# A change to a kernel

A Trainium2 kernel in raw Bass. Each change is traced through the code before it is run; then its result is given, and at the end why.

## The inputs

From the reference program:

~~~python
D_MODEL = 1024
BATCH = 1
SEQ = 256
DEPTH = 2
DEC_BATCH = 8
DEC_SEQ = 1
PAST_LEN = 2048
PAGE_SIZE = 128
D_MIX = D_MODEL
C_CONV = 3 * D_MIX // 8
C_POOL = D_MIX // 4
C_ATT = D_MIX - C_CONV - C_POOL
HEAD_DIM = 64
N_HEADS = C_ATT // HEAD_DIM
CONV_W = 31
POOL_WINDOWS = (2, 4, 8, 16)
N_POOL_GROUPS = 4
POOL_GC = C_POOL // N_POOL_GROUPS
POOL_BUF = 15
DILATIONS = (1, 4, 16)
KEYS_PER_PATTERN = 128
N_PAT = 3
SEG = KEYS_PER_PATTERN + 1
MAX_WINDOW = 2048
ROPE_THETA = 10000.0
EPS = 1e-6
Q_BLOCK = 64
D_IN = 3 * C_CONV + 2 * C_POOL + 4 * C_ATT
kernel_name = "hymba_conv_pool_dilated_decoder_step"
_drawn_inputs = setup_inputs
def setup_inputs(seed: int = 0) -> dict:
    key = jax.random.key(seed)
    ks = jax.random.split(key, 20)
    f32 = jnp.float32
    win_buf = min(MAX_WINDOW, PAST_LEN)
    n = lambda i, shape, s: s * jax.random.normal(ks[i], shape, f32)
    return {
        "x_prompt": n(0, (BATCH, SEQ, D_MODEL), 1.0),
        "x_sample": n(1, (DEC_BATCH, DEC_SEQ, D_MODEL), 1.0),
        "state_conv": n(2, (DEPTH, DEC_BATCH, CONV_W - 1, C_CONV), 0.5),
        "state_pool": n(3, (DEPTH, DEC_BATCH, POOL_BUF, C_POOL), 0.6),
        "cache_k_win": n(4, (DEPTH, DEC_BATCH, win_buf, N_HEADS, HEAD_DIM), 1.0),
        "cache_v_win": n(5, (DEPTH, DEC_BATCH, win_buf, N_HEADS, HEAD_DIM), 0.6),
        "norm_g": 1.0 + n(6, (DEPTH, D_MODEL), 0.05),
        "w_in": n(7, (DEPTH, D_MODEL, D_IN), D_MODEL ** -0.5),
        "conv_w": n(8, (DEPTH, CONV_W, C_CONV), CONV_W ** -0.5),
        "conv_b": n(9, (DEPTH, C_CONV), 0.02),
        "ln_g": 1.0 + n(10, (DEPTH, C_CONV), 0.05),
        "ln_b": n(11, (DEPTH, C_CONV), 0.02),
        "pool_w": n(12, (DEPTH, N_POOL_GROUPS, POOL_GC, POOL_GC), POOL_GC ** -0.5),
        "pool_scale": 1.0 + n(13, (DEPTH, C_POOL), 0.1),
        "q_norm_g": 1.0 + n(14, (DEPTH, HEAD_DIM), 0.05),
        "k_norm_g": 1.0 + n(15, (DEPTH, HEAD_DIM), 0.05),
        "w_out": n(16, (DEPTH, D_MIX, D_MODEL), 0.5 * D_MIX ** -0.5),
    }
def setup_inputs(seed=0):
    import zlib
    import numpy as np
    out = dict(_drawn_inputs(seed))
    spreads = {}
    factors = {'conv_b': 8.0, 'ln_g': 6.088, 'ln_b': 8.0, 'pool_scale': 3.163, 'q_norm_g': 21.592}
    for name, (base, spread) in spreads.items():
        noise = np.random.default_rng([zlib.crc32(name.encode()), seed]).standard_normal(out[name].shape)
        drawn = base * np.exp(spread * noise) if base else spread * noise
        out[name] = __import__('jax').numpy.asarray(drawn.astype(out[name].dtype))
    for name, factor in factors.items():
        out[name] = (out[name] * factor).astype(out[name].dtype)
    return out
~~~

## The kernel

This version passes the check below. Parts that the changes do not touch are left out, as marked.

~~~python
from contextlib import ExitStack
import numpy as np
import concourse.bass as bass
from concourse import mybir
F32 = mybir.dt.float32
ALU = mybir.AluOpType
ACT = mybir.ActivationFunctionType
AX = mybir.AxisListType
P = 128
DEPTH, D_MODEL, SEQ, NS, PAST = 2, 1024, 256, 8, 2048
C_CONV, C_POOL, C_ATT, HD = 384, 256, 384, 64
NH = C_ATT // HD
CONV_W, POOL_BUF, POOL_WINDOWS = 31, 15, (2, 4, 8, 16)
DILATIONS, KEYS = (1, 4, 16), 128
EPS = 1e-6
D_IN = 3 * C_CONV + 2 * C_POOL + 4 * C_ATT
T = SEQ + NS
KD = D_MODEL // P
CT, PT_, AT = C_CONV // P, C_POOL // P, C_ATT // P
TAIL = CONV_W - 1
PER_S = P // NS
PAIRS = NS // 2
SAMPLE_ORDER = [s + PAIRS * e for s in range(PAIRS) for e in range(2)]
SCALE = float(HD) ** -0.5
MASKED = -1e30
GATHER = []
# ... lines 27 to 31 left out
SLOTS = sum(g[2] for g in GATHER)
NEW = SLOTS
SCORE_CUTS = [(a, a + 4) for a in range(0, SLOTS, 4)]
COL = {}
_c = 0
for _n, _w in (("a_val", C_CONV), ("a_glu", C_CONV), ("a_gate", C_CONV), ("b_val", C_POOL), ("b_gate", C_POOL),
               ("q", C_ATT), ("k", C_ATT), ("v", C_ATT), ("c_gate", C_ATT)):
    COL[_n] = _c
    _c += _w
ROW_CW = 0
ROW_PS = CONV_W * CT
HALVED = ROW_PS + PT_
ROW_CB = HALVED
ROW_LG = ROW_CB + CT
ROW_LB = ROW_LG + CT
ROW_NG = ROW_LB + CT
ROW_QN = ROW_NG + KD
ROW_KN = ROW_QN + 1
ROWS = ROW_KN + 1
PROJ = []
# ... lines 52 to 54 left out
PROJ += [("q", t, "w1", t * P) for t in range(AT)]
PROJ += [("k", t, "w1", C_ATT + t * P) for t in range(AT)]
PROJ += [("v", t, "w1", 2 * C_ATT + t * P) for t in range(AT)]
PROJ += [("c_gate", t, "w0", 2 * C_POOL + t * P) for t in range(AT)]
PROJ += [("b_val", t, "w0", t * P) for t in range(PT_)]
PROJ += [("b_gate", t, "w0", C_POOL + t * P) for t in range(PT_)]
NPROJ = len(PROJ)
PIDX = {(g, t): n for n, (g, t, _, _) in enumerate(PROJ)}
GATES = [(g, t) for g, t, _, _ in PROJ if g in ("a_glu", "a_gate", "c_gate", "b_gate")]
GATE_USED = {"a_glu": "u_ok", "c_gate": "sig_c_ok", "a_gate": "sig_a_ok", "b_gate": "sig_b_ok"}
NGATES = len(GATES)
TANH_SET, LOG_SET = "exp_and_others", "natural_log_exp_and_others"
RING = 3
NRING = NPROJ + KD
assert NRING % RING == 0
CONV_TAPS = CONV_W * CT
# ... lines 71 to 73 left out
SV_CUTS = [(0, 8), (8, 16), (16, SLOTS + 1)]
# ... lines 75 to 87 left out
}
def taps_of(counts, done):
    left, out = list(counts), []
    while sum(left):
        t = max(range(CT), key=lambda i: (left[i] > 0, not (out and out[-1][1] == i), left[i]))
        out.append((done[t], t))
        done[t] += 1
        left[t] -= 1
    return out
SCHEDULE = ["par", "rms"]
TAPS = []
_done = [0] * CT
for _n in range(NPROJ):
    SCHEDULE.append(("proj", _n))
    _steps = list(_behind.get(_n, []))
    if PROJ[_n][0] in ("a_glu", "a_gate", "c_gate", "b_gate"):
        _at = [i for i, _s in enumerate(_steps) if _s[0] == "score"]
        _steps.insert(_at[0] + 1 if _at else 0, ("gate", _n))
    SCHEDULE += _steps
    if _n in _taps:
        _new = taps_of(_taps[_n], _done)
        SCHEDULE.append(("conv", len(TAPS), len(TAPS) + len(_new)))
        TAPS += _new
assert _done == [CONV_W] * CT, _done
SCHEDULE += [("wout", m) for m in range(KD)]
TR = {}
for _s in SCHEDULE:
    if _s in ("par", "st0", "st1", "qb", "kb", "vb", "conv_p", "conv_s", "pool_ps", "spT") or \
            (isinstance(_s, tuple) and _s[0] in ("vtok", "ktok", "probT")):
        TR[_s] = len(TR)
NTR = len(TR)
ST = {}
for _s in SCHEDULE:
    if _s in ("rms", "ln1", "ln2") or (isinstance(_s, tuple) and _s[0] == "norm"):
        ST[_s] = len(ST)
NST = len(ST)
NRT = 2 * AT + PT_
TABLE_BEFORE = {("proj", 0): TANH_SET, ("norm", 0): LOG_SET, ("proj", PIDX[("c_gate", 0)]): TANH_SET,
                "ln2": LOG_SET, ("proj", PIDX[("b_gate", 0)]): TANH_SET, ("wout", 0): LOG_SET}
assert set(TABLE_BEFORE) <= set(SCHEDULE)
ACT_SCHEDULE = [_s for _s in SCHEDULE if _s != "ln2"]
ACT_SCHEDULE.insert(ACT_SCHEDULE.index(("proj", PIDX[("b_gate", 0)])), "ln2")
HALF_ROWS, PIECE_ROWS = 1008, 3
HALVES = [(kind, s, h) for kind in ("k", "v") for s in range(NS) for h in range(2)]
BULK_DMAS = DEPTH * len(HALVES) + 2
XROUNDS = 5
def sample_rows(s):
    first = 2 * PER_S * (s // 2) + s % 2
    return slice(first, first + 2 * PER_S - 1, 2)
def multiplicity(off):
    return sum((off >= 0) & (off % d == 0) & (off <= d * KEYS) for d in DILATIONS)
def constants():
    f = np.float32
    half = HD // 2
    inv = np.power(f(10000.0), -np.arange(half, dtype=f) / f(half)).astype(f)
    pos = np.concatenate([np.arange(SEQ), np.full(NS, PAST)]).astype(f)
    ang = (pos[None, :] * inv[:, None]).astype(f)
    part = np.arange(P)
    cos, sin = np.cos(ang)[part % half].astype(f), np.sin(ang)[part % half].astype(f)
    ident = np.eye(P, dtype=f)
    heads = (part[:, None] // HD == part[None, :] // HD).astype(f)
    rot = np.zeros((P, P), f)
    for m in range(P):
        rot[m + half if m % HD < half else m - half, m] = -1.0 if m % HD < half else 1.0
    def log_of(c):
        return np.where(c > 0, np.log(np.maximum(c, 1)), MASKED).astype(f)
    i, j = part[:, None], np.arange(SEQ)[None, :]
    bias = np.concatenate([log_of(multiplicity(i - j[:, :P])), log_of(multiplicity(P + i - j))], axis=1)
    sample, a = 2 * (part // (2 * PER_S)) + part % 2, part[:, None] % (2 * PER_S) // 2
# ... lines 157 to 171 left out
    return at, np.ascontiguousarray(np.concatenate(list(parts.values()), axis=1))
def trunk_program(nc, ins, const, const_at, outs):
    (y_prompt, y_sample, o_conv_p, o_pool_p, o_k_p, o_v_p, o_conv_s, o_pool_s, o_k_s, o_v_s) = outs
    with ExitStack() as ctx:
        def sb(name, shape):
            return ctx.enter_context(nc.sbuf_tensor(name, shape, F32))
        def bank(name):
            return ctx.enter_context(nc.psum_tensor(name, [P, 512], F32))
        def sem(name):
            return ctx.enter_context(nc.semaphore(name))
        cst = sb("cst", [P, const.shape[1]])
        C = {name: cst[:, a:b] for name, (a, b) in const_at.items()}
        ones = sb("ones", [P, P])
        w0 = sb("w0", [P, KD, 3 * C_CONV])
        w1 = sb("w1", [P, KD, 3 * C_ATT])
        wbuf = {"w0": w0, "w1": w1}
        kv = sb("kv", [P, SLOTS, C_ATT])
        x_tok = kv[:, :, :].rearrange("p a b -> p (a b)")
        xT = sb("xT", [P, KD, T])
# ... lines 191 to 206 left out
        vT = sb("vT", [P, AT, T])
        v_tok = sb("v_tok", [P, 2, C_ATT])
        k_tok = sb("k_tok", [P, 2, C_ATT])
        qb = sb("qb", [P, C_ATT])
        kvb = sb("kvb", [P, 2, C_ATT])
        rep = sb("rep", [P, AT, P])
        prod = flat[:, 0:C_ATT]
        ssc = sb("ssc", [P, SLOTS + 1, NH])
        spr = sb("spr", [P, SLOTS + 1, NH])
        spm = sb("spm", [P, (SLOTS + 1) * NH, NS])
        spsum = sb("spsum", [P, NH * NS])
        srl = sb("srl", [NH * NS, 1])
        so = sb("so", [P, C_ATT])
        mx = sb("mx", [P, 4, 32])
        mx2 = sb("mx2", [P, 2])
# ... lines 222 to 244 left out
        ps = bank("ps")
        prt = bank("prt")
        psc = bank("psc")
        ptr = bank("ptr")
        po = bank("po")
        per = {}
        S = {}
        for name, n in dict(
                par_in=10 * 16, st_in=2 * 16, pw_in=4 * 16, q_in=16, v_w_in=16, b_in=16, c_in=16,
                a_val_in=16, a_gate_in=16, a_in=16, wo_in=16, k_in=3 * NS * 16, v_in=3 * NS * 16,
                v_out=16, k_out=16, new_out=4 * 16, tail_out=4 * 16, state_out=2 * 16,
                pj_full=NRING, pj_free0=NRING // RING, pj_free1=NRING // RING, pj_free2=NRING // RING,
                tr_full=NTR, tr_free=NTR, st_full=NST, st_free=NST, rt_full=NRT, rt_free=NRT,
                sc_full=NH + 1, sc_free=NH + 1, o_full=NH, o_free=AT,
                xsq=KD, r_h_ok=1, h_ok=KD, qk_raw=2 * AT, qk_r=2 * AT, qk_ok=2 * AT,
                v_raw=AT, rep_ok=3, sig_ok=NGATES, u_ok=CT, sig_c_ok=AT, sig_a_ok=CT, sig_b_ok=PT_,
                nmax_ok=NH, p_raw=NH, p_ok=NH, kprod_ok=len(SCORE_CUTS), ks_used=len(SCORE_CUTS), ssub=1, sexp=1, spm_ok=1, so_ok=1,
                conv_ok=CONV_TAPS, yc_ok=1,
                ysq=1, rstd_ok=1, z_ok=1, ztanh=1, b_val_ok=PT_, pd_ok=1,
                mix_a=1, mix_b=PT_, mix_c=AT, mix_s=1, xT_ok=KD).items():
            S[name] = sem(name)
            per[name] = n
        early_in, const_in, x_in = sem("early_in"), sem("const_in"), sem("x_in")
        squared, diagonal_ok = sem("squared"), sem("diagonal_ok")
        bulk_out, y_out = sem("bulk_out"), sem("y_out")
        zeroed, x_turned, x_copied = sem("zeroed"), sem("x_turned"), sem("x_copied")
        y_turned, y_copied = sem("y_turned"), sem("y_copied")
        dve_done = sem("dve_done")
        block = ctx.enter_context(nc.Block())
        START = ("pj_free0", "pj_free1", "pj_free2", "tr_free", "rt_free", "sc_free", "o_free")
        first = {name: 1 for name in START}
        def nth(l, name, n):
            return l * per[name] + n + first.get(name, 0)
        cache = {"k": ins["cache_k_win"], "v": ins["cache_v_win"]}
        @block.sync
        def _(sp):
            def one(name, l):
                return ins[name][bass.ds(l, 1)]
            def gather(kind, l, name, used=None):
                at = 0
                for lo, d, n in GATHER:
                    if used is not None:
                        last = next(i for i, (a, b) in enumerate(SCORE_CUTS) if b >= at + n)
                        sp.wait_ge(S[used], nth(l, used, last + 1))
                    for s in SAMPLE_ORDER:
                        rows = one(f"cache_{kind}_win", l)[:, s, lo:lo + d * n * PER_S]
                        rows = rows.rearrange("o (a b e) h d -> (o a) b e (h d)", a=PER_S, e=d)[:, :, 0, :]
                        sp.dma_start(kv[sample_rows(s), at:at + n, :], rows).then_inc(S[name], 16)
                    at += n
            def weights(l, buf, at, w_name, c0, n, name):
                sp.dma_start(buf[:, :, at:at + n],
                             one(w_name, l)[:, :, c0:c0 + n].rearrange("o (k p) n -> p (o k) n", p=P))\
                    .then_inc(S[name], 16)
            def params(l):
                sp.wait_ge(S["tr_full"], nth(l - 1, "tr_full", TR["par"] + 1))
                for r0, name, pat in ((ROW_CW, "conv_w", "o w (t c) -> (o w t) c"), (ROW_CB, "conv_b", "o (t c) -> (o t) c"),
                                      (ROW_LG, "ln_g", "o (t c) -> (o t) c"), (ROW_LB, "ln_b", "o (t c) -> (o t) c"),
                                      (ROW_PS, "pool_scale", "o (t c) -> (o t) c"), (ROW_NG, "norm_g", "o (t c) -> (o t) c")):
                    src = one(name, l).rearrange(pat, c=P)
                    sp.dma_start(prow[r0:r0 + src.shape[0], :], src).then_inc(S["par_in"], 16)
                for r0, name in ((ROW_QN, "q_norm_g"), (ROW_KN, "k_norm_g")):
                    for h in range(2):
                        sp.dma_start(prow[r0:r0 + 1, h * HD:(h + 1) * HD], one(name, l)).then_inc(S["par_in"], 16)
            def states(l):
                sp.wait_ge(S["tr_full"], nth(l - 1, "tr_full", TR["st1"] + 1))
                sp.dma_start(st_conv[:, :, :], one("state_conv", l).rearrange("o (r s) w c -> (o s w) r c", r=2)
                             ).then_inc(S["st_in"], 16)
                sp.dma_start(st_pool[:, :], one("state_pool", l).rearrange("o s w c -> (o s w) c")).then_inc(S["st_in"], 16)
            early = const_at["eps"][1]
            sp.dma_start(x_tok[:, 0:2 * D_MODEL].rearrange("p (r d) -> p r d", r=2),
                         ins["x_prompt"].rearrange("b (r p) d -> p (b r) d", p=P)).then_inc(x_in, 16)
            sp.dma_start(x_tok[0:NS, 2 * D_MODEL:3 * D_MODEL],
                         ins["x_sample"].rearrange("s t d -> (s t) d")).then_inc(x_in, 16)
            sp.dma_start(cst[:, 0:early], const[:, 0:early]).then_inc(early_in, 16)
            weights(0, w0, 0, "w_in", COL["a_val"], 2 * C_CONV, "a_val_in")
            sp.dma_start(cst[:, early:], const[:, early:]).then_inc(const_in, 16)
            for l in range(DEPTH):
                if l > 0:
                    sp.wait_ge(S["pj_full"], nth(l - 1, "pj_full", NPROJ))
                    weights(l, w0, 0, "w_in", COL["a_val"], 3 * C_CONV, "a_in")
                else:
                    weights(l, w0, 2 * C_CONV, "w_in", COL["a_gate"], C_CONV, "a_gate_in")
                sp.wait_ge(zeroed, 1)
                if l > 0:
                    sp.wait_ge(S["rt_full"], nth(l, "rt_full", 0))
                for g in range(len(POOL_WINDOWS)):
                    r = 64 * (g % 2)
                    sp.dma_start(pw[r:r + 64, g // 2, r:r + 64], one("pool_w", l)[:, g].rearrange("o c d -> (o c) d"))\
                        .then_inc(S["pw_in"], 16)
                sp.wait_ge(x_copied, XROUNDS)
                if l > 0:
                    sp.wait_ge(S["sc_full"], nth(l - 1, "sc_full", NH + 1))
                gather("k", l, "k_in")
                sp.wait_ge(S["pj_full"], nth(l, "pj_full", PIDX[("a_gate", CT - 1)] + 1))
                weights(l, w0, 0, "w_in", COL["b_val"], 2 * C_POOL, "b_in")
                gather("v", l, "v_in", "ks_used")
                for name, out, keep in (("state_conv", o_conv_s, TAIL - 1), ("state_pool", o_pool_s, POOL_BUF - 1)):
                    sp.dma_start(out[bass.ds(l, 1), :, 0:keep].rearrange("o s w c -> (o s) (w c)"),
                                 one(name, l)[:, :, 1:keep + 1].rearrange("o s w c -> (o s) (w c)"))\
                        .then_inc(S["state_out"], 16)
                if l < DEPTH - 1:
                    params(l + 1)
                    states(l + 1)
            for r in range(2):
                sp.wait_ge(y_copied, 2 * r + 2)
                sp.dma_start(y_prompt.rearrange("b (r p) d -> r p (b d)", p=P)[r], x_tok[:, r * D_MODEL:(r + 1) * D_MODEL]).then_inc(y_out, 16)
            sp.wait_ge(y_copied, XROUNDS)
            sp.dma_start(y_sample.rearrange("s t d -> (s t) d"), x_tok[0:NS, 2 * D_MODEL:3 * D_MODEL]).then_inc(y_out, 16)
            sp.wait_ge(bulk_out, 16 * BULK_DMAS)
            for name in ("v_out", "k_out", "new_out", "tail_out", "state_out"):
                sp.wait_ge(S[name], DEPTH * per[name])
            sp.wait_ge(y_out, 48)
        @block.gpsimd
        def _(pool):
            for name in START:
                pool.sem_inc(S[name], 1)
            pool.wait_ge(S["a_gate_in"], 16)
            for l in reversed(range(DEPTH)):
                for kind, s, h in HALVES:
                    cache, out = (ins["cache_k_win"], o_k_s) if kind == "k" else (ins["cache_v_win"], o_v_s)
                    a, b = h * HALF_ROWS, (h + 1) * HALF_ROWS
                    dst = out[l, s, a:b].rearrange("(c e r) h d -> c e (r h d)", c=16, r=PIECE_ROWS)
                    src = cache[l, s, a + 1:b + 1].rearrange("(c e r) h d -> c e (r h d)", c=16, r=PIECE_ROWS)
                    pool.dma_start(dst, src, max_dma_last_dim=PIECE_ROWS * C_ATT * 4).then_inc(bulk_out, 16)
            for cache, out in ((ins["cache_k_win"], o_k_s), (ins["cache_v_win"], o_v_s)):
                pool.dma_start(out.rearrange("l s t h d -> (l s) (t h d)")[:, 2 * HALF_ROWS * C_ATT:(PAST - 1) * C_ATT],
                               cache.rearrange("l s t h d -> (l s) (t h d)")[:, (2 * HALF_ROWS + 1) * C_ATT:]).then_inc(bulk_out, 16)
        @block.tensor
        def _(pe):
            def turn(out, in_, rows):
                return nc.tensor.transpose(out, in_, C["ident"][0:rows, 0:rows])
            pe.wait_ge(early_in, 16)
            pe.wait_ge(x_in, 32)
            for u in range(XROUNDS):
                if u >= 2:
                    pe.wait_ge(x_copied, u - 1)
                out = (psc, po)[u % 2]
                if u < 4:
                    r, k0 = u // 2, 4 * (u % 2)
                    for k in range(4):
                        col = r * D_MODEL + (k0 + k) * P
                        last = turn(out[:, k * P:(k + 1) * P], x_tok[:, col:col + P], P)
                else:
                    for k in range(KD):
                        col = 2 * D_MODEL + k * P
                        last = turn(out[:, k * NS:(k + 1) * NS], x_tok[0:NS, col:col + P], NS)
                last.then_inc(x_turned, 1)
            def sum_squares(k):
                return nc.tensor.matmul(ps[:, 0:T], ones[:, :], hT[:, k, :], start=(k == 0), stop=(k == KD - 1))
            pe.wait_ge(diagonal_ok, 1)
            nc.tensor.matmul(ps[:, 0:P], ones[:, :], diagonal[:, 0:P], start=True, stop=True)
            nc.tensor.matmul(ps[:, P:SEQ], ones[:, :], diagonal[:, P:SEQ], start=True, stop=True)
            nc.tensor.matmul(ps[:, SEQ:T], ones[0:NS, :], diagonal[0:NS, SEQ:T], start=True, stop=True).then_inc(S["st_full"], 1)
            for l in range(DEPTH):
                def tr_use(step):
                    pe.wait_ge(S["tr_free"], nth(l, "tr_free", TR[step]))
                for step in SCHEDULE:
                    kind = step[0] if isinstance(step, tuple) else step
                    if kind == "par":
                        pe.wait_ge(S["par_in"], nth(l, "par_in", per["par_in"]))
# ... lines 405 to 414 left out
                    elif kind == "st1":
# ... lines 416 to 420 left out
                        last.then_inc(S["tr_full"], 1)
                    elif kind == "proj":
                        n = step[1]
                        group, t, buf, col = PROJ[n]
                        if t == 0:
                            if group[0] == "a":
                                if l == 0 and group != "a_glu":
                                    pe.wait_ge(S[f"{group}_in"], 16)
                                else:
                                    pe.wait_ge(S["a_in"], 16 * l)
                            elif group == "v":
# ... lines 432 to 443 left out
                    elif kind == "norm":
                        i = step[1]
                        if l == 0 and i == 0:
                            pe.wait_ge(const_in, 16)
                        pe.wait_ge(S["qk_raw"], nth(l, "qk_raw", i + 1))
# ... lines 449 to 452 left out
                    elif kind in ("vtok", "ktok"):
                        j = step[1]
                        if kind == "vtok":
                            pe.wait_ge(S["v_raw"], nth(l, "v_raw", AT))
                        else:
                            pe.wait_ge(S["qk_ok"], nth(l, "qk_ok", 2 * AT))
                        tr_use(step)
                        for t in range(AT):
                            src = vT[:, t, j * P:(j + 1) * P] if kind == "vtok" else qk[:, AT + t, j * P:(j + 1) * P]
                            last = turn(ptr[:, t * P:(t + 1) * P], src, P)
                        last.then_inc(S["tr_full"], 1)
# ... lines 464 to 498 left out
                    elif kind == "spv":
# ... lines 500 to 505 left out
                        for j in range(a, b):
                            v = kv[:, j, :] if j < NEW else kvb[:, 1, :]
                            nc.tensor.matmul(psc[0:NH * NS, 0:C_ATT], spm[:, j * NH:(j + 1) * NH, :].rearrange("p h s -> p (h s)"), v,
                                             start=(j == 0), stop=(j == SLOTS))
                        if b == SLOTS + 1:
                            nc.tensor.matmul(psc[0:NH * NS, C_ATT:C_ATT + 1], spsum[:, :], ones[:, 0:1], start=True, stop=True)\
                                .then_inc(S["sc_full"], 1)
                    elif kind == "spT":
# ... lines 514 to 549 left out
                    elif kind == "ln2":
# ... lines 551 to 554 left out
                        last.then_inc(S["st_full"], 1)
                    elif kind == "wout":
                        m = step[1]
                        n = NPROJ + m
# ... lines 559 to 561 left out
                        for k in range(KD):
                            if m == 0 and k == 0:
                                pe.wait_ge(S["mix_a"], nth(l, "mix_a", 1))
                            if m == 0 and k == CT + PT_:
                                pe.wait_ge(S["mix_c"], nth(l, "mix_c", AT))
                                pe.wait_ge(S["mix_s"], nth(l, "mix_s", 1))
                            if m == 0 and k == CT:
                                pe.wait_ge(S["mix_b"], nth(l, "mix_b", PT_))
                            last = nc.tensor.matmul(pj[n % RING][:, 0:T], w1[:, k, m * P:(m + 1) * P], mix[:, k, :],
# ... lines 571 to 577 left out
                        if m == KD - 1:
                            pe.wait_ge(S["xsq"], nth(l, "xsq", KD))
                            sum_squares(m).then_inc(S["st_full"], 1)
            pe.wait_ge(S["xT_ok"], nth(DEPTH - 1, "xT_ok", KD))
            for u in range(XROUNDS):
                if u >= 2:
# ... lines 584 to 586 left out
                if u < 4:
                    for k in range(4):
                        last = turn(out[:, k * P:(k + 1) * P], xT[:, k0 + k, r * P:(r + 1) * P], P)
                    last.then_inc(y_turned, 1)
                else:
                    for k in range(4):
                        turn(out[0:NS, k * P:(k + 1) * P], xT[:, k, SEQ:T], P)
# ... lines 594 to 597 left out
        def _(act):
            A = nc.scalar.activation
            nc.scalar.preload_act_table_set(LOG_SET)
            for r0, name, pat in ((ROW_CW, "conv_w", "o w (t c) -> (o w t) c"), (ROW_CB, "conv_b", "o (t c) -> (o t) c"),
                                  (ROW_LG, "ln_g", "o (t c) -> (o t) c"), (ROW_LB, "ln_b", "o (t c) -> (o t) c"),
                                  (ROW_PS, "pool_scale", "o (t c) -> (o t) c"), (ROW_NG, "norm_g", "o (t c) -> (o t) c")):
                src = ins[name][bass.ds(0, 1)].rearrange(pat, c=P)
                act.dma_start(prow[r0:r0 + src.shape[0], :], src).then_inc(S["par_in"], 16)
            for r0, name in ((ROW_QN, "q_norm_g"), (ROW_KN, "k_norm_g")):
                for h in range(2):
                    act.dma_start(prow[r0:r0 + 1, h * HD:(h + 1) * HD], ins[name][bass.ds(0, 1)]).then_inc(S["par_in"], 16)
            act.wait_ge(x_in, 32)
            act.wait_ge(early_in, 16)
            unused = hT[:, :, :].rearrange("p k c -> p (k c)")
            for r in range(2):
                A(unused[:, r * D_MODEL:(r + 1) * D_MODEL], x_tok[:, r * D_MODEL:(r + 1) * D_MODEL], ACT.Square,
                  accum_out=x_sum[:, r:r + 1])
            A(mix[0:NS, :, :].rearrange("p k c -> p (k c)")[:, 0:D_MODEL], x_tok[0:NS, 2 * D_MODEL:3 * D_MODEL], ACT.Square,
              accum_out=x_sum[0:NS, 2:3]).then_inc(squared, 1)
            act.wait_ge(squared, 1)
            def weights(l, buf, at, w_name, c0, n, name):
                act.dma_start(buf[:, :, at:at + n],
                              ins[w_name][bass.ds(l, 1)][:, :, c0:c0 + n].rearrange("o (k p) n -> p (o k) n", p=P))\
                    .then_inc(S[name], 16)
            act.dma_start(st_conv[:, :, :], ins["state_conv"][bass.ds(0, 1)].rearrange("o (r s) w c -> (o s w) r c", r=2)
                          ).then_inc(S["st_in"], 16)
            act.dma_start(st_pool[:, :], ins["state_pool"][bass.ds(0, 1)].rearrange("o s w c -> (o s w) c")).then_inc(S["st_in"], 16)
            act.wait_ge(S["a_val_in"], 16)
            weights(0, w1, 0, "w_in", COL["q"], 3 * C_ATT, "q_in")
            for l in range(DEPTH):
                def rsqrt_of(dst, src, scale, free_n, ok_sem, n):
                    A(dst, src, ACT.Ln, scale=scale, bias=C["eps"]).then_inc(S["st_free"], 1)
                    act.wait_ge(S["st_free"], nth(l, "st_free", free_n))
                    A(dst, dst, ACT.Exp, scale=-0.5).then_inc(S[ok_sem], 1)
                    act.wait_ge(S[ok_sem], nth(l, ok_sem, n))
                for step in ACT_SCHEDULE:
                    kind = step[0] if isinstance(step, tuple) else step
                    if step in TABLE_BEFORE:
                        nc.scalar.preload_act_table_set(TABLE_BEFORE[step])
                    if kind == "st0":
                        act.wait_ge(S["tr_full"], nth(l, "tr_full", TR[step] + 1))
                        A(u_smp[:, 0:2, :, 0:TAIL], ptr[:, 0:480].rearrange("p (t s w) -> p t s w", t=2, s=NS), ACT.Copy,
                          scale=2.0).then_inc(S["tr_free"], 1)
                        act.wait_ge(S["tr_free"], nth(l, "tr_free", TR[step] + 1))
                    elif kind == "st1":
                        act.wait_ge(S["tr_full"], nth(l, "tr_full", TR[step] + 1))
                        A(u_smp[:, 2, :, 0:TAIL], ptr[:, 0:240].rearrange("p (s w) -> p s w", s=NS), ACT.Copy, scale=2.0)
                        nc.scalar.copy(p_smp[:, :, :, 0:POOL_BUF],
                                            ptr[:, 240:480].rearrange("p (t s w) -> p t s w", t=2, s=NS)).then_inc(S["tr_free"], 1)
                        act.wait_ge(S["tr_free"], nth(l, "tr_free", TR[step] + 1))
                    elif kind == "rms":
                        act.wait_ge(S["st_full"], nth(l, "st_full", ST[step] + 1))
                        rsqrt_of(r_h[:, :], ps[:, 0:T], 1.0 / D_MODEL, ST[step] + 1, "r_h_ok", 1)
                    elif kind == "proj":
                        n = step[1]
                        group, t, _, _ = PROJ[n]
# ... lines 654 to 656 left out
                        if group in "qk":
                            i = n - PIDX[("q", 0)]
                            if i >= 2:
                                act.wait_ge(S["qk_ok"], nth(l, "qk_ok", i - 1))
                            A(sq[:, i % 2, :], src, ACT.Square)
                            gain = par[:, ROW_QN:ROW_QN + 1] if group == "q" else par[:, ROW_KN:ROW_KN + 1]
                            if i == 0:
                                act.wait_ge(S["tr_free"], nth(l, "tr_free", TR["par"] + 1))
# ... lines 665 to 673 left out
                        elif (group, t) in GATES:
# ... lines 675 to 682 left out
                            if (group, t) == ("a_gate", CT - 1):
                                weights(l, w0, 2 * C_POOL, "w_in", COL["c_gate"], C_ATT, "c_in")
                        elif group == "b_val":
                            nc.scalar.copy(p_ext[:, t, POOL_BUF:], src[:, 0:SEQ])
# ... lines 687 to 693 left out
                    elif kind in ("vtok", "ktok"):
                        j = step[1]
                        tok, out, name = (v_tok, o_v_p, "v_out") if kind == "vtok" else (k_tok, o_k_p, "k_out")
                        if j == 0 and l > 0:
                            act.wait_ge(S[name], l * per[name])
                        act.wait_ge(S["tr_full"], nth(l, "tr_full", TR[step] + 1))
                        nc.scalar.copy(tok[:, j, :], ptr[:, 0:C_ATT]).then_inc(S["tr_free"], 1)
                        act.wait_ge(S["tr_free"], nth(l, "tr_free", TR[step] + 1))
                        if j == 1:
                            act.dma_start(out[bass.ds(l, 1)].rearrange("l b (r p) h d -> p (l b r) (h d)", p=P),
                                          tok[:, :, :]).then_inc(S[name], 16)
                    elif kind in ("rep_q", "rep_k", "rep_v"):
# ... lines 706 to 708 left out
                        elif kind == "rep_k":
                            act.wait_ge(S["qk_ok"], nth(l, "qk_ok", 2 * AT))
                            act.wait_ge(S["tr_full"], nth(l, "tr_full", TR["qb"] + 1))
                            i, src = 1, qk[:, AT:2 * AT]
                        else:
                            act.wait_ge(S["tr_full"], nth(l, "tr_full", TR["kb"] + 1))
                            i, src = 2, vT[:, :]
# ... lines 716 to 721 left out
                    elif kind in ("kb", "vb"):
                        j = 0 if kind == "kb" else 1
                        if kind == "kb" and l > 0:
                            act.wait_ge(S["new_out"], l * per["new_out"])
                        act.wait_ge(S["tr_full"], nth(l, "tr_full", TR[step] + 1))
                        nc.scalar.copy(kvb[:, j, :], ptr[:, 0:C_ATT]).then_inc(S["tr_free"], 1)
                        act.wait_ge(S["tr_free"], nth(l, "tr_free", TR[step] + 1))
                        out = (o_k_s, o_v_s)[j]
                        for r in range(2):
                            act.dma_start(out[bass.ds(l, 1), r:NS:2, PAST - 1].rearrange("l s h d -> (l s) (h d)"),
# ... lines 732 to 751 left out
                    elif kind in ("conv_p", "conv_s", "pool_ps"):
                        if kind == "conv_p" and l > 0:
                            act.wait_ge(S["tail_out"], l * per["tail_out"])
                        copies = {"conv_p": ((t_conv_p, ptr[0:TAIL, 0:C_CONV], o_conv_p, None),),
# ... lines 756 to 758 left out
                        act.wait_ge(S["tr_full"], nth(l, "tr_full", TR[step] + 1))
                        for dst, src, _, _ in copies:
                            last = A(dst[:, :], src, ACT.Copy, scale=0.5 if kind in ("conv_p", "conv_s") else 1.0)
                        last.then_inc(S["tr_free"], 1)
                        act.wait_ge(S["tr_free"], nth(l, "tr_free", TR[step] + 1))
                        for dst, _, out, row in copies:
                            o = out[bass.ds(l, 1)].rearrange("l b w c -> (l b w) c") if row is None else \
                                out[bass.ds(l, 1), :, row].rearrange("l s c -> (l s) c")
                            act.dma_start(o, dst[:, :]).then_inc(S["tail_out"], 16)
                    elif kind == "ln1":
                        act.wait_ge(S["yc_ok"], nth(l, "yc_ok", 1))
                        A(lns, yc[:, :, :], ACT.Square).then_inc(S["ysq"], 1)
                        act.wait_ge(S["ysq"], nth(l, "ysq", 1))
                    elif kind == "ln2":
                        act.wait_ge(S["st_full"], nth(l, "st_full", ST[step] + 1))
                        rsqrt_of(r_h[:, :], ps[:, 0:T], 1.0 / C_CONV, ST[step] + 1, "rstd_ok", 1)
                    elif kind == "ln3":
                        act.wait_ge(S["z_ok"], nth(l, "z_ok", 1))
                        A(lns, yc[:, :, :], ACT.Tanh, scale=0.5).then_inc(S["ztanh"], 1)
                        act.wait_ge(S["ztanh"], nth(l, "ztanh", 1))
                    elif kind == "wout":
                        m = step[1]
                        act.wait_ge(S["xT_ok"], nth(l, "xT_ok", m + 1))
                        A(hT[:, m, :], xT[:, m, :], ACT.Square).then_inc(S["xsq"], 1)
                        if l + 1 < DEPTH and m == 5:
                            act.wait_ge(S["pj_full"], nth(l, "pj_full", NPROJ + 6))
                            weights(l + 1, w1, 0, "w_in", COL["q"], 2 * C_ATT, "q_in")
                        if l + 1 < DEPTH and m == KD - 1:
                            act.wait_ge(S["pj_full"], nth(l, "pj_full", NRING))
                            weights(l + 1, w1, 2 * C_ATT, "w_in", COL["v"], C_ATT, "v_w_in")
                        if m == KD - 1:
                            act.wait_ge(S["xsq"], nth(l, "xsq", KD))
            for u in range(XROUNDS):
                act.wait_ge(y_turned, u + 1)
                src = (psc, po)[u % 2]
                r, k0 = u // 2, 4 * (u % 2)
                if u < 4:
                    nc.scalar.copy(x_tok[:, r * D_MODEL + k0 * P:r * D_MODEL + (k0 + 4) * P], src[:, :]).then_inc(y_copied, 1)
                else:
                    nc.scalar.copy(x_tok[0:NS, 2 * D_MODEL:2 * D_MODEL + 512], src[0:NS, :])
                    nc.scalar.copy(x_tok[0:NS, 2 * D_MODEL + 512:3 * D_MODEL], ptr[0:NS, :]).then_inc(y_copied, 1)
        @block.vector
        def _(dve):
            V = nc.vector
            V.memset(ones[:, :], 1.0)
            V.memset(u_ext[:, :, 0:TAIL], 0.0)
            V.memset(p_ext[:, :, 0:POOL_BUF], 0.0)
            V.memset(mx[:, :, :], 0.0)
            V.memset(so[:, :], 0.0)
            V.memset(pw[:, :, :], 0.0).then_inc(zeroed, 1)
            dve.wait_ge(zeroed, 1)
            dve.wait_ge(early_in, 16)
            dve.wait_ge(squared, 1)
            for r in range(2):
                V.tensor_scalar(diagonal[:, r * P:(r + 1) * P], C["ident"], x_sum[:, r:r + 1], None, ALU.mult)
            V.tensor_scalar(diagonal[0:NS, SEQ:T], C["ident"][0:NS, 0:NS], x_sum[0:NS, 2:3], None, ALU.mult).then_inc(diagonal_ok, 1)
            dve.wait_ge(diagonal_ok, 1)
            for u in range(XROUNDS):
                dve.wait_ge(x_turned, u + 1)
                src = (psc, po)[u % 2]
                if u < 4:
                    r, k0 = u // 2, 4 * (u % 2)
                    V.tensor_copy(xT[:, k0:k0 + 4, r * P:(r + 1) * P], src[:, :].rearrange("p (k c) -> p k c", k=4))\
                        .then_inc(x_copied, 1)
                else:
                    V.tensor_copy(xT[:, :, SEQ:T], src[:, 0:KD * NS].rearrange("p (k c) -> p k c", k=KD)).then_inc(x_copied, 1)
            dve.wait_ge(x_copied, XROUNDS)
            for l in range(DEPTH):
                chain = [0]
                def link(ins):
                    chain[0] += 1
                    ins.then_inc(dve_done, 1)
                    dve.wait_ge(dve_done, l * DVE_LINKS + chain[0])
                def sigmoid(group, t):
                    e = GATES.index((group, t))
                    dve.wait_ge(S["sig_ok"], nth(l, "sig_ok", e + 1))
                    return ex[:, e % 2, :]
                for step in SCHEDULE:
                    kind = step[0] if isinstance(step, tuple) else step
                    if kind == "par":
                        dve.wait_ge(S["tr_full"], nth(l, "tr_full", TR[step] + 1))
# ... lines 840 to 848 left out
                    elif kind == "norm":
                        i = step[1]
                        if l == 0 and i == 0:
                            dve.wait_ge(const_in, 16)
                        dve.wait_ge(S["qk_raw"], nth(l, "qk_raw", i + 1))
# ... lines 854 to 861 left out
                    elif kind == "gate":
# ... lines 863 to 866 left out
                        if group == "a_glu":
# ... lines 868 to 874 left out
                            dve.sem_inc(S[f"pj_free{(n - 1) % RING}"], 1)
                        elif group in ("c_gate", "a_gate", "b_gate"):
                            dst, name = {"c_gate": (sig_c, "sig_c_ok"), "a_gate": (sig_a, "sig_a_ok"), "b_gate": (sig_b, "sig_b_ok")}[group]
                            s = sigmoid(group, t)
                            V.scalar_tensor_tensor(out=dst[:, t, :], in0=s, scalar=1.0, in1=src,
                                                   op0=ALU.add, op1=ALU.mult).then_inc(S[name], 1)
                            dve.wait_ge(S[name], nth(l, name, t + 1))
                            dve.sem_inc(free, 1)
                    elif kind == "qb":
                        dve.wait_ge(S["tr_full"], nth(l, "tr_full", TR[step] + 1))
                        V.tensor_copy(qb[:, :], ptr[:, 0:C_ATT]).then_inc(S["tr_free"], 1)
                        dve.wait_ge(S["tr_free"], nth(l, "tr_free", TR[step] + 1))
                    elif kind == "score":
# ... lines 888 to 949 left out
                    elif step == ("spv", len(SV_CUTS) - 1):
                        dve.wait_ge(S["sc_full"], nth(l, "sc_full", NH + 1))
                        rows = NH * NS
                        link(V.reciprocal(srl[:, :], psc[0:rows, C_ATT:C_ATT + 1]))
                        V.tensor_scalar(so[0:rows, :], psc[0:rows, 0:C_ATT], srl[:, :], None, ALU.mult).then_inc(S["so_ok"], 1)
                        dve.wait_ge(S["so_ok"], nth(l, "so_ok", 1))
                        dve.sem_inc(S["sc_free"], 1)
# ... lines 957 to 985 left out
                    elif kind == "pool":
                        dve.wait_ge(S["b_val_ok"], nth(l, "b_val_ok", PT_))
                        L = POOL_BUF + SEQ
# ... lines 989 to 1047 left out
DVE_LINKS = 40
_INS = ["x_prompt", "x_sample", "state_conv", "state_pool", "cache_k_win", "cache_v_win", "norm_g", "w_in", "conv_w",
        "conv_b", "ln_g", "ln_b", "pool_w", "pool_scale", "q_norm_g", "k_norm_g", "w_out"]
_OUTS = [(1, SEQ, D_MODEL), (NS, 1, D_MODEL), (DEPTH, 1, TAIL, C_CONV), (DEPTH, 1, POOL_BUF, C_POOL),
         (DEPTH, 1, SEQ, NH, HD), (DEPTH, 1, SEQ, NH, HD), (DEPTH, NS, TAIL, C_CONV), (DEPTH, NS, POOL_BUF, C_POOL),
         (DEPTH, NS, PAST, NH, HD), (DEPTH, NS, PAST, NH, HD)]
def kernel(**inputs):
# ... lines 1055 to 1057 left out
    arrays, ins = {}, {}
    for name in _INS:
        a = np.ascontiguousarray(inputs[name])
        arrays[f"in_{name}"] = a
        ins[name] = nc.dram_tensor(f"in_{name}", a.shape, F32, kind="ExternalInput").ap()
    at, table = constants()
    arrays["in_const"] = table
    const = nc.dram_tensor("in_const", table.shape, F32, kind="ExternalInput").ap()
    outs = [nc.dram_tensor(f"out_{i}", s, F32, kind="ExternalOutput").ap() for i, s in enumerate(_OUTS)]
# ... lines 1067 to 1070 left out
~~~

## The check

Each version is built for the chip and then run in the instruction-level simulator with its race detector on. The run must end, and the outputs must be finite and agree with the reference within bounds. A version can fail by a data race, a semaphore race, a deadlock, NaN or inf, wrong values, a read of memory that it has not written, or a refusal by the build. The simulator fills memory that was never written with NaN and refuses most reads of bytes that still belong to an earlier tile.

## Change 1, to the kernel above

~~~diff
--- before.py
+++ after.py
@@ -129,7 +129,9 @@
 ACT_SCHEDULE.insert(ACT_SCHEDULE.index(("proj", PIDX[("b_gate", 0)])), "ln2")
 HALF_ROWS, PIECE_ROWS = 1008, 3
 HALVES = [(kind, s, h) for kind in ("k", "v") for s in range(NS) for h in range(2)]
-BULK_DMAS = DEPTH * len(HALVES) + 2
+ACT_AFTER = {("proj", PIDX[("b_gate", 0)]): 3, ("wout", 0): 2, ("wout", 2): 2, ("wout", 4): 1}
+ACT_HALVES = sum(ACT_AFTER.values())
+BULK_DMAS = DEPTH * len(HALVES) + 2 - ACT_HALVES
 XROUNDS = 5
 def sample_rows(s):
     first = 2 * PER_S * (s // 2) + s % 2
@@ -266,7 +268,7 @@
             per[name] = n
         early_in, const_in, x_in = sem("early_in"), sem("const_in"), sem("x_in")
         squared, diagonal_ok = sem("squared"), sem("diagonal_ok")
-        bulk_out, y_out = sem("bulk_out"), sem("y_out")
+        bulk_out, last_out, y_out = sem("bulk_out"), sem("last_out"), sem("y_out")
         zeroed, x_turned, x_copied = sem("zeroed"), sem("x_turned"), sem("x_copied")
         y_turned, y_copied = sem("y_turned"), sem("y_copied")
         dve_done = sem("dve_done")
@@ -351,6 +353,7 @@
             sp.wait_ge(y_copied, XROUNDS)
             sp.dma_start(y_sample.rearrange("s t d -> (s t) d"), x_tok[0:NS, 2 * D_MODEL:3 * D_MODEL]).then_inc(y_out, 16)
             sp.wait_ge(bulk_out, 16 * BULK_DMAS)
+            sp.wait_ge(last_out, 16 * ACT_HALVES)
             for name in ("v_out", "k_out", "new_out", "tail_out", "state_out"):
                 sp.wait_ge(S[name], DEPTH * per[name])
             sp.wait_ge(y_out, 48)
@@ -360,7 +363,7 @@
                 pool.sem_inc(S[name], 1)
             pool.wait_ge(S["a_gate_in"], 16)
             for l in reversed(range(DEPTH)):
-                for kind, s, h in HALVES:
+                for kind, s, h in HALVES if l > 0 else HALVES[:-ACT_HALVES]:
                     cache, out = (ins["cache_k_win"], o_k_s) if kind == "k" else (ins["cache_v_win"], o_v_s)
                     a, b = h * HALF_ROWS, (h + 1) * HALF_ROWS
                     dst = out[l, s, a:b].rearrange("(c e r) h d -> c e (r h d)", c=16, r=PIECE_ROWS)
@@ -624,6 +627,13 @@
             act.dma_start(st_pool[:, :], ins["state_pool"][bass.ds(0, 1)].rearrange("o s w c -> (o s w) c")).then_inc(S["st_in"], 16)
             act.wait_ge(S["a_val_in"], 16)
             weights(0, w1, 0, "w_in", COL["q"], 3 * C_ATT, "q_in")
+            last_copies = iter(HALVES[-ACT_HALVES:])
+            def copy_half(kind, s, h):
+                cache, out = (ins["cache_k_win"], o_k_s) if kind == "k" else (ins["cache_v_win"], o_v_s)
+                a, b = h * HALF_ROWS, (h + 1) * HALF_ROWS
+                dst = out[0, s, a:b].rearrange("(c e r) h d -> c e (r h d)", c=16, r=PIECE_ROWS)
+                src = cache[0, s, a + 1:b + 1].rearrange("(c e r) h d -> c e (r h d)", c=16, r=PIECE_ROWS)
+                act.dma_start(dst, src, max_dma_last_dim=PIECE_ROWS * C_ATT * 4).then_inc(last_out, 16)
             for l in range(DEPTH):
                 def rsqrt_of(dst, src, scale, free_n, ok_sem, n):
                     A(dst, src, ACT.Ln, scale=scale, bias=C["eps"]).then_inc(S["st_free"], 1)
@@ -786,6 +796,9 @@
                         if l + 1 < DEPTH and m == KD - 1:
                             act.wait_ge(S["pj_full"], nth(l, "pj_full", NRING))
                             weights(l + 1, w1, 2 * C_ATT, "w_in", COL["v"], C_ATT, "v_w_in")
+                    if l == DEPTH - 1 and step in ACT_AFTER:
+                        for _ in range(ACT_AFTER[step]):
+                            copy_half(*next(last_copies))
                         if m == KD - 1:
                             act.wait_ge(S["xsq"], nth(l, "xsq", KD))
             for u in range(XROUNDS):
~~~

### Trace

1. The diff, hunk by hunk.
- Constants: `ACT_AFTER` maps four steps to counts, `ACT_HALVES` is their sum, and `BULK_DMAS` loses `ACT_HALVES`.
- Semaphores: `last_out` is added beside `bulk_out` and `y_out`.
- Sync engine, tail: one wait is added, `sp.wait_ge(last_out, 16 * ACT_HALVES)`.
- GpSimd: layer 0 issues `HALVES[:-ACT_HALVES]` instead of all of `HALVES`.
- ScalarE, before the layer loop: the iterator `last_copies` and the helper `copy_half`, which issues a DRAM-to-DRAM copy on the ScalarE queue and increments `last_out`.
- ScalarE, step loop: a new `if l == DEPTH - 1 and step in ACT_AFTER:` with a loop of `copy_half` calls, placed above the existing lines `if m == KD - 1:` and `act.wait_ge(S["xsq"], nth(l, "xsq", KD))`.

2. Counts. `HALVES` has 2 kinds x 8 samples x 2 halves = 32 entries. `ACT_HALVES` = 3 + 2 + 2 + 1 = 8. The new `BULK_DMAS` = 64 + 2 - 8 = 58. GpSimd runs `reversed(range(DEPTH))`: layer 1 issues 32, layer 0 issues 24, and the two tail copies make 58. The wait for 16 * 58 = 928 equals what is issued. `last_out` would get 8 * 16 = 128, which is what the sync engine waits for. The totals agree.

3. Coverage. Are any bytes copied twice, or left out? `HALVES[-8:]` is kind "v", samples 4 to 7, both halves. GpSimd in layer 0 stops at index 23, which is ("v", 3, 1). `copy_half` uses `out[0, s, a:b]` and `cache[0, s, a + 1:b + 1]`, the same rows that GpSimd formerly used for l = 0. Each region has one writer. The row PAST - 1 and the tail rows from 2016 lie outside a:b, since b is at most 2016. No overlap arises.

4. Legality of the new copies. 1008 rows = 16 * 21 * 3, so the rearrangement divides evenly. One run is 3 * 384 * 4 = 4608 bytes. With c = 16 outermost, each of 16 engines gets 21 runs plus the completion descriptor if one run is one descriptor. That is far below the 65,535 per engine that the Trainium skill's DMA page gives as the limit on this queue. The copy is plain, without cast, accumulate or transpose, so the ScalarE queue may carry it. All eight have their own semaphore, and it is waited only at its full total. This place is sound.

5. Names in `copy_half`. `cache`, `out`, `a`, `b`, `dst` and `src` are assigned inside the nested function, so they are local to it. The outer `cache` dictionary is not overwritten. `act` is the enclosing parameter. `for _ in range(...)` binds a local `_` which the printed lines use only as a throwaway. No name fault appears here.

6. The step loop after the edit, by indentation. The `elif kind == "wout":` branch sits at 20 spaces and its body at 24. The new `if l == DEPTH - 1 and step in ACT_AFTER:` sits at 20 spaces, so it ends the whole if/elif chain. The unchanged `if m == KD - 1:` at 24 spaces is therefore no longer in the "wout" branch. It has become the second statement in the body of the new `if`. Two consequences need checking: where the wait has vanished, and where it has newly appeared.

7. Where it vanished. In layer 0, at m = 7, ScalarE formerly waited for `xsq` = 0 * 8 + 8 = 8. Now l = 0 fails the new condition, so there is no wait. In layer 1, ("wout", 7) is not a key of `ACT_AFTER`, so again there is none. Does ScalarE need it? TensorE still has `pe.wait_ge(S["xsq"], nth(l, "xsq", KD))` before `sum_squares(m)`, which increments `st_full`. ScalarE's first compute of layer 1 is the "rms" step, which waits for `st_full`, so that work comes after the squares. After layer 1, ScalarE waits for `y_turned`, reads `psc`, `po` and `ptr`, and writes `x_tok`; none of these is `hT`. The loss alone shows no race in the printed lines.

8. Where it appeared. In layer 1 the new body runs at four steps. The first in `ACT_SCHEDULE` is ("proj", PIDX[("b_gate", 0)]), because every "proj" step precedes every "wout" step. The test there is `m == KD - 1`. What is `m` at that point? In ScalarE's function the printed binding is `m = step[1]` inside the "wout" branch. Python keeps it after the branch and across iterations of `for l`.

9. Run by hand. Layer 0: the condition `l == DEPTH - 1` is 0 == 1, false at every step; the "wout" steps bind m = 0, 1, ..., 7. Layer 0 ends with m = 7. Layer 1: "rms" and the projections run with m still 7, as no printed branch rebinds it before "wout". At ("proj", b_gate 0) the body issues three copies, then tests 7 == 7, which is true. It emits `act.wait_ge(S["xsq"], nth(1, "xsq", 8))`. `per["xsq"]` is KD = 8 and "xsq" is not in `START`, so the value is 1 * 8 + 8 = 16.

10. Can `xsq` reach 16 there? The printed increment is `A(hT[:, m, :], xT[:, m, :], ACT.Square).then_inc(S["xsq"], 1)`, on ScalarE itself, once per "wout" step. Layer 0 gives 8. The next eight come from the "wout" steps of layer 1, which stand behind this wait in ScalarE's own program. The value stays at 8 while the wait asks for 16, and the engine waits for itself. TensorE only waits on `xsq` in the printed lines.

11. Could omitted lines rescue it? Several ScalarE lines are left out, and a rebinding of `m` in one of them would change the test. Nothing printed shows one. Omitted lines could also increment `xsq`, but `per["xsq"]` = 8 matches the eight printed squares exactly.

12. The later trips, for completeness. At ("wout", 0), ("wout", 2) and ("wout", 4) of layer 1, m would be 0, 2 and 4, so the test would be false and the copies would total 3 + 2 + 2 + 1 = 8. These are never reached on the machine.

13. How the stop spreads. ScalarE does not reach the layer 1 "wout" steps, so `xsq` stays below what TensorE needs and `y_copied` is never raised. The sync engine stays at `y_copied`, then could not get its 128 on `last_out`, with only 48 issued. Nothing times the wait out inside the kernel.

14. Weighing. The copies, counts and regions are sound. The fault is a wait that changed its enclosing block, and with the stale m = 7 it becomes a self-wait in layer 1. It is met on every schedule, since one in-order instruction stream both waits and would increment. No race or wrong value found above comes earlier. The forecast is a deadlock on ScalarE; the remaining doubt lies in the omitted lines that might rebind `m`.

Verdict before the run: it deadlocks (chance of passing: 3 in 100).

### Result

The version deadlocked.

~~~text
DeadlockException: Deadlock detected!
simulate(): machine quiescent with 10 timeline(s) still parked — deadlock:
  Core 0: ACT waits for an instruction of its own.
  Core 0: ACT is stuck at I-2020 (EventSemaphore, just before kernel.py:771): xsq (Sem132) is 8 and must be >= 16. ACT I-2035 (Activation, kernel.py:792) would add 1, but comes 9 instructions after this wait, on the same engine; 7 more instructions would add to it.
  Core 0: SP is stuck at I-199 (DMACopy, kernel.py:352): y_copied (Sem179) is 0 and must be >= 2. ACT I-2056 (TensorCopy, kernel.py:809) would add 1, but comes 22 instructions after I-2020, where ACT is stuck; 4 more instructions would add to it.
  Core 0: DVE is stuck at I-3160 (TensorScalarPtr, kernel.py:1050): ztanh (Sem159) is 1 and must be >= 2. ACT I-2027 (Activation, kernel.py:787) would add 1, but comes 5 instructions after I-2020, where ACT is stuck.
  Core 0: PE is stuck at I-1317 (Matmult, kernel.py:528): rt_free (Sem127) is 15 and must be >= 16. DVE I-3176 (EventSemaphore, just before kernel.py:1028) would add 1, but comes 9 instructions after I-3160, where DVE is stuck; 1 more instruction would add to it.
  Core 0: PL is stuck at I-3237 (EventSemaphore, just after kernel.py:373): barrier_Pool_Activation_PE_DVE_SP_gather (Sem96) is 0 and must be >= 4. ACT I-3228 (Drain, just after kernel.py:812) would add 1, but comes 29 instructions after I-2020, where ACT is stuck; 3 more instructions would add to it.
~~~

## Trying a fix

Steps 6, 9 and 10 of the trace found this fault: ACT stops at the `xsq` wait, value 8 against 16, and the squares that would add to it come later on ACT. The repair has to return `if m == KD - 1:` and its wait to the "wout" branch, ahead of the new `if`.

~~~diff
--- before.py
+++ after.py
@@ -797,9 +797,9 @@
                             act.wait_ge(S["pj_full"], nth(l, "pj_full", NRING))
                             weights(l + 1, w1, 2 * C_ATT, "w_in", COL["v"], C_ATT, "v_w_in")
+                        if m == KD - 1:
+                            act.wait_ge(S["xsq"], nth(l, "xsq", KD))
                     if l == DEPTH - 1 and step in ACT_AFTER:
                         for _ in range(ACT_AFTER[step]):
                             copy_half(*next(last_copies))
-                        if m == KD - 1:
-                            act.wait_ge(S["xsq"], nth(l, "xsq", KD))
             for u in range(XROUNDS):
                 act.wait_ge(y_turned, u + 1)
~~~

The wait is emitted only at ("wout", 7), after ACT has issued all eight squares of its layer, so its counts of 8 and 16 are reachable. The copies stay at their four steps: 3 + 2 + 2 + 1 = 8 make 128 on `last_out`, and GpSimd's 58 make 928 on `bulk_out`. Regions are disjoint and only inputs are read. What remains is a fault in layer 1 that the early stop hid, which seems unlikely. Chance of passing: 95 in 100.

The patched version passed the check.

The pass confirms that with the wait back under "wout" the run ends, the race detector reports nothing and the outputs agree; the patched version was not run on a chip. The patch cures the fault: the wait again stands behind the squares that it counts. It adds no order beyond what the kernel had before the change, and gives up no part of the change, since all eight copies stay on ScalarE at their steps.

## Why change 1 failed

The deciding rule comes from the code and the message: one in-order instruction stream waits for a count that only its own later instructions can complete. A chip would hang too (not run): the Trainium skill's page on debugging hangs names an unsatisfiable set of semaphore waits as a cause.

Before the change, the "wout" branch protected these lines: `m` was bound in the same pass, and the wait followed the eighth square of its layer.

The trace in hindsight. Steps 6 and 8 to 10 decided it, and they hold.

Step 11's doubt, that left-out ScalarE lines might rebind `m` or raise `xsq`, is settled: the wait was emitted, and the increments that the message lists as still to come are eight, as many as the squares of layer 1. Step 13's spread holds; the message adds the links through `ztanh` and `rt_free`, which the trace did not name. Steps 2 to 5, on the copies, fit the patched version, which keeps them unchanged and passed. Step 7, on losing the wait, rested on printed lines only; the failing run did pass the end of layer 0 without that wait and stopped only at the deadlock, but it never reached the end of layer 1.

To carry over. When a block is inserted at a shallower indentation in an unrolled step loop, check which following lines it captures, and which stale value a loop variable such as `m` holds there; then compare each captured wait with the increments that its own engine issues only later.
